# A change to a kernel

A Trainium2 kernel in Tile. Each change is traced through the code before it is run; then its result is given, and at the end why.

## The inputs

From the reference program:

~~~python
D_MODEL = 1024
BATCH = 1
SEQ = 512
DEPTH = 2
GRID_W = 64
CTX_LEN = 256
NORM_EPS = 1e-6
HEAD_DIM = 64
DIFF_HEADS = 4
DIFF_VDIM = 2 * HEAD_DIM
DIFF_WIDTH = DIFF_HEADS * DIFF_VDIM
DIFF_PROJ = 3 * DIFF_WIDTH
DIFF_SUBLN_EPS = 1e-5
Q_BLOCK = 128
ROPE_BASE = 10000.0
ROPE_AXIS_DIM = HEAD_DIM // 2
RWKV_HEADS = 8
RWKV_WIDTH = RWKV_HEADS * HEAD_DIM
DECAY_LORA = 64
ICLR_LORA = 64
GATE_LORA = 128
RWKV_PROJ = 3 * RWKV_WIDTH + DECAY_LORA + ICLR_LORA + GATE_LORA
RWKV_SPLITS = (RWKV_WIDTH, 2 * RWKV_WIDTH, 3 * RWKV_WIDTH, 3 * RWKV_WIDTH + DECAY_LORA, 3 * RWKV_WIDTH + DECAY_LORA + ICLR_LORA)
RWKV_GN_EPS = 64e-5
EVEN_PROJ = DIFF_PROJ + RWKV_PROJ
MIX_WIDTH = DIFF_WIDTH + RWKV_WIDTH
SSM_INNER = 2 * D_MODEL
SSM_HEAD_DIM = 64
SSM_HEADS = SSM_INNER // SSM_HEAD_DIM
SSM_GROUPS = 4
SSM_HEADS_PER_GROUP = SSM_HEADS // SSM_GROUPS
SSM_STATE = 128
SSM_CONV = 5
SSM_CHUNK = 128
SSM_CONV_CH = SSM_INNER + 2 * SSM_GROUPS * SSM_STATE
SSM_NORM_EPS = 1e-5
~~~

The reference program's inputs, by name, type and shape:

~~~text
x: float32 [1, 512, 1024]
c: float32 [1, 1024]
ctx: float32 [1, 256, 1024]
c_ctx: float32 [1024]
ada_w: float32 [2, 1024, 6144]
ada_b: float32 [2, 6144]
norm_mix: float32 [2, 1024]
norm_ffn: float32 [2, 1024]
ev_w_in: float32 [1, 1024, 3328]
ev_w_out: float32 [1, 1024, 1024]
diff_lambda: float32 [1, 4, 64]
diff_subln: float32 [1, 128]
rwkv_mu: float32 [1, 2, 1792]
rwkv_w0: float32 [1, 2, 512]
rwkv_w_up: float32 [1, 2, 64, 512]
rwkv_a0: float32 [1, 2, 512]
rwkv_a_up: float32 [1, 2, 64, 512]
rwkv_g_up: float32 [1, 128, 512]
rwkv_k_k: float32 [1, 512]
rwkv_k_a: float32 [1, 512]
rwkv_r_k: float32 [1, 8, 64]
rwkv_ln_w: float32 [1, 512]
rwkv_ln_b: float32 [1, 512]
ssm_w_in: float32 [1, 1024, 5184]
ssm_conv_w: float32 [1, 5, 3072]
ssm_conv_b: float32 [1, 3072]
ssm_dt_bias: float32 [1, 2, 32]
ssm_a_log: float32 [1, 2, 32]
ssm_d: float32 [1, 32]
ssm_norm_w: float32 [1, 2048]
ssm_w_out: float32 [1, 2048, 1024]
ffn_w_up: float32 [2, 1024, 5632]
ffn_conv_w: float32 [2, 3, 2816]
ffn_conv_b: float32 [2, 2816]
ffn_w_down: float32 [2, 2816, 1024]
final_norm: float32 [1024]
~~~

## The kernel

This version passes the check below. Parts that the changes do not touch are left out, as marked.

~~~python
import math
from contextlib import ExitStack
import numpy as np
import concourse.bass as bass
from concourse import mybir
F32 = mybir.dt.float32
F32R = mybir.dt.float32r
AF = mybir.ActivationFunctionType
ALU = mybir.AluOpType
AX = mybir.AxisListType
PSUM = bass.MemoryType.PSUM
DRAM = bass.MemoryType.DRAM
D = 1024
KD = 8
NCTX = 256
NLAT = 512
T = 768
EVEN = 3328
SSM_IN = 5184
HID = 2816
NH = 22
EPS = 1e-6
CDEC = math.exp(-0.5)
def param_layout():
    cols = {}
    n = 0
    for name, w in (
        ("ada_b", 96), ("norm_mix", 16), ("norm_ffn", 16), ("final_norm", 8),
        ("mu", 28), ("w0", 8), ("a0", 8), ("k_k", 4), ("k_a", 4), ("r_k", 4), ("ln_w", 4), ("ln_b", 4),
        ("subln", 1), ("lamv", 256), ("conv_w", 120), ("conv_b", 24), ("norm_w", 16), ("ffn_cw", 132),
        ("ffn_cb", 44), ("dt_bias", 1), ("a_log", 1), ("d", 16),
    ):
        cols[name] = (n, w)
        n += w
    return cols, n
PCOLS, NPAR = param_layout()
def const_layout():
    cols = {}
    n = 0
    for name, w in (("ident", 128), ("bd", 128), ("mask", 128), ("triu", 128), ("tril", 128), ("rc", 512), ("rs", 512)):
        cols[name] = (n, w)
        n += w
    return cols, n
CCOLS, NCST = const_layout()
def shape_constants():
    p = np.arange(128)
    c = np.zeros((128, NCST), np.float32)
    def put(name, v):
        o, w = CCOLS[name]
        c[:, o:o + w] = v
# ... lines 51 to 53 left out
    s = (p % 64)[:, None]
    put("mask", np.concatenate([s < t[None, :], s <= t[None, :]], axis=1))
    put("triu", p[:, None] <= p[None, :])
    put("tril", p[:, None] >= p[None, :])
    tok = np.arange(NLAT)
    inv = (np.float32(10000.0) ** (-np.arange(0, 32, 2, dtype=np.float32) / np.float32(32))).astype(np.float32)
    pos = np.stack([tok // 64, tok % 64]).astype(np.float32)
    axis = (p // 32) % 2
    ang = (pos[axis] * inv[p % 16][:, None]).astype(np.float32)
    sign = np.where(p % 32 < 16, -1.0, 1.0)[:, None]
    put("rc", np.cos(ang.astype(np.float64)))
    put("rs", sign * np.sin(ang.astype(np.float64)))
    return c
def host_layout(inp):
    f = {k: np.asarray(v) for k, v in inp.items()}
    par = np.zeros((128, NPAR), np.float32)
    def put(name, v):
        o, w = PCOLS[name]
        par[:, o:o + w] = v
    def cols(v):
        return np.ascontiguousarray(v).reshape(-1, 128).T
    for name, key in (
        ("ada_b", "ada_b"), ("norm_mix", "norm_mix"), ("norm_ffn", "norm_ffn"), ("final_norm", "final_norm"),
# ... lines 77 to 83 left out
    put("dt_bias", np.tile(f["ssm_dt_bias"].reshape(64), 2)[:, None])
    put("a_log", np.tile(f["ssm_a_log"].reshape(64), 2)[:, None])
    put("d", np.repeat(f["ssm_d"].reshape(16, 2), 64, axis=1).T)
    allx = np.concatenate([f["ctx"][0], f["x"][0]], axis=0)
    xT = np.ascontiguousarray(allx.reshape(T, KD, 128).transpose(2, 1, 0))
    cT = np.ascontiguousarray(np.stack([f["c"][0], f["c_ctx"]], axis=-1).reshape(KD, 128, 2).transpose(1, 0, 2))
    lora = np.concatenate([f["rwkv_w_up"][0], f["rwkv_a_up"][0]], axis=1).transpose(1, 0, 2)
    return {
        "xT": xT, "cT": cT, "par": par, "cst": shape_constants(),
        "ada_w": f["ada_w"], "ev_w_in": f["ev_w_in"][0], "ev_w_out": f["ev_w_out"][0],
# ... lines 94 to 97 left out
SEG_ALL = ((1, 0, NCTX), (0, NCTX, T))
SEG_LAT = ((0, 0, NLAT),)
def build(tc, a, out, dump=None, stop=None):
    nc = tc.nc
    V, S, G, PE, SY = nc.vector, nc.scalar, nc.gpsimd, nc.tensor, nc.sync
    if dump is None:
        def dump(name, ap):
            return None
    def act(o, i, func, bias=0.0, scale=1.0, **kw):
        S.activation(out=o, in_=i, func=func, bias=bias, scale=scale, **kw)
    def tt(o, x, y, op):
        V.tensor_tensor(out=o, in0=x, in1=y, op=op)
    def ts(o, x, s1, op0, s2=None, op1=None):
        if op1 is None:
            V.tensor_scalar(out=o, in0=x, scalar1=s1, scalar2=None, op0=op0)
        else:
            V.tensor_scalar(out=o, in0=x, scalar1=s1, scalar2=s2, op0=op0, op1=op1)
    def stt(o, x, s, y, op0, op1):
        V.scalar_tensor_tensor(out=o, in0=x, scalar=s, in1=y, op0=op0, op1=op1)
    def split(hi, lo, src):
        act(hi, src, AF.Copy)
        tt(lo, src, hi.bitcast(F32), ALU.subtract)
    MUL, ADD, SUB, MAX, MIN = ALU.mult, ALU.add, ALU.subtract, ALU.max, ALU.min
    with ExitStack() as es:
        cp = es.enter_context(tc.tile_pool(name="cp", bufs=1))
        wp = es.enter_context(tc.tile_pool(name="wp", bufs=3))
        pd = None
        wsp = None
        dr = es.enter_context(tc.tile_pool(name="dr", bufs=1, space=DRAM))
        par = cp.tile([128, NPAR], F32, name="par")
        cst = cp.tile([128, NCST - 1024], F32, name="cst")
        SY.dma_start(out=par, in_=a["par"])
        SY.dma_start(out=cst, in_=a["cst"][:, 0:NCST - 1024])
        def P(name, i=0, n=1):
            o, w = PCOLS[name]
            return par[:, o + i:o + i + n]
        def C(name):
            o, w = CCOLS[name]
            return cst[:, o:o + w]
        ident = C("ident")
        bd = C("bd")
        small = cp.tile([128, 16], F32, name="small")
        V.memset(small[:, 0:1], 1.0)
        ones = small[:, 0:1]
        mod = cp.tile([128, 2, 48, 2], F32, name="mod")
        am = cp.tile([128, 2, 2, 8, 2], F32, name="am")
        cs = cp.tile([128, KD, 32], F32, name="cs")
        V.memset(cs, 0.0)
        ct = cp.tile([128, KD, 2], F32, name="ct")
        SY.dma_start(out=ct, in_=a["cT"])
        act(cs[:, :, 0:2], ct, AF.Silu)
        def wload(src, k, m):
            w = wp.tile([128, 8, 128], F32, tag="ws", name="ws")
            SY.dma_start(out=w[:, 0:k, 0:m], in_=src.rearrange("(k p) m -> p k m", p=128))
            return w[:, 0:k, 0:m]
        def wsplit(src, k):
            w = wload(src, k, 128)
            hi = wsp.tile([128, 8, 128], F32R, tag="wh", name="wh")[:, 0:k, :]
            lo = wsp.tile([128, 8, 128], F32R, tag="wl", name="wl")[:, 0:k, :]
            split(hi, lo, w)
            return hi, lo
        def mm3(ps, whl, xhl, k0, nk, segs, first=True, last=True, xk0=0):
            wh, wl = whl
            xh, xl = xhl
            for k in range(nk):
                for j, (w, x) in enumerate(((wh, xh), (wh, xl), (wl, xh))):
                    for po, lo, hi in segs:
                        PE.matmul(ps[:, po:po + hi - lo], lhsT=w[:, k0 + k, :], rhs=x[:, xk0 + k, lo:hi],
                                  start=(first and k == 0 and j == 0), stop=(last and k == nk - 1 and j == 2))
        DSEG = ((256, 0, NCTX), (512, NCTX, T))
        LSEG = ((512, 0, NLAT),)
        LSEG_OFF = ((512, NCTX, T),)
        def dense_ps():
            return pd.tile([128, 1024], F32, tag="d", name="dps")
        def ada(layer, blocks, pool, tag="t", bufs=2):
            for b0 in range(blocks[0], blocks[1], 4):
                ps = pool.tile([128, 512], F32, tag=tag, name="adaps", bufs=bufs)
                for g in range(4):
                    b = b0 + g
                    w = wload(a["ada_w"][layer][:, b * 128:(b + 1) * 128], KD, 128)
                    for k in range(KD):
                        PE.matmul(ps[32 * g:32 * g + 32, 0:128], lhsT=cs[:, k, :], rhs=w[:, k, :],
                                  start=(k == 0), stop=(k == KD - 1))
                ev = wp.tile([128, 128], F32, tag="adaev", name="adaev", bufs=2)
                act(ev, ps[:, 0:128], AF.Copy)
                PE.transpose(ps[:, 128:256], ev, ident)
                tt(mod[:, layer, b0:b0 + 4, :],
                   ps[:, 128:256].rearrange("p (g c) -> p g c", g=4)[:, :, 0:2],
                   P("ada_b", layer * 48 + b0, 4).unsqueeze(2).to_broadcast([128, 4, 2]), ADD)
        def prep_am(layer, which, pname):
            stt(am[:, layer, which], mod[:, layer, 8 + 24 * which:16 + 24 * which, :], 1.0,
                P(pname, layer * 8, 8).unsqueeze(2).to_broadcast([128, 8, 2]), ADD, MUL)
        def rsqrt_small(v, n):
            w = wp.tile([128, 4, 48], F32, tag="rsq", name="rsq", bufs=2)
            r, t = w[:, 0, 0:n], w[:, 1, 0:n]
            act(r, v, AF.Sqrt)
            V.reciprocal(out=r, in_=r)
            tt(t, r, r, MUL)
            tt(t, t, v, MUL)
            ts(t, t, -0.5, MUL, 1.5, ADD)
            tt(r, r, t, MUL)
            return r
        def bcast_rows(ps, off, r, nt):
            for i in range(nt):
                PE.matmul(ps[:, off + i * 128:off + (i + 1) * 128], lhsT=r[:, i:i + 1].to_broadcast([128, 128]),
                          rhs=ident, start=True, stop=True)
        def bcast_heads(ps, off, r, nt):
            for i in range(nt):
                for e in range(2):
                    PE.matmul(ps[64 * e:64 * e + 64, off + i * 128:off + (i + 1) * 128],
                              lhsT=r[:, 2 * i + e:2 * i + e + 1].to_broadcast([128, 64]), rhs=ident, start=True, stop=True)
        def norm_rows(x, sqf, n, nk, col, scale, eps):
            nt = n // 128
            ps = dense_ps()
            for k in range(nk):
                sq = sqf(k)
                act(sq, x(k), AF.Square)
                for i in range(nt):
                    PE.matmul(ps[:, 16 * i:16 * i + 1], lhsT=sq[:, i * 128:(i + 1) * 128], rhs=col,
                              start=(k == 0 and i == 0), stop=(k == nk - 1 and i == nt - 1))
            v = wp.tile([128, 48], F32, tag="rsv", name="rsv", bufs=2)[:, 0:nt]
            ts(v, ps[:, 0:16 * nt].rearrange("p (i c) -> p i c", c=16)[:, :, 0], scale, MUL, eps, ADD)
            r = rsqrt_small(v, nt)
            bcast_rows(ps, 1024 - n, r, nt)
            return ps[:, 1024 - n:1024]
        def norm_mod(pool, x, h, layer, which, segs, n):
            rs = norm_rows(lambda k: x[:, k, :], lambda k: pool.tile([128, n], F32, tag="sq", name="sq", bufs=2),
                           n, KD, ones, 1.0 / D, EPS)
            hh, hl = h
            for k in range(KD):
                t = pool.tile([128, n], F32, tag="nt", name="nt", bufs=2)
                tt(t, x[:, k, :], rs, MUL)
                for c, lo, hi in segs:
                    act(t[:, lo:hi], t[:, lo:hi], AF.Identity, bias=mod[:, layer, 24 * which + k, c:c + 1],
                        scale=am[:, layer, which, k, c:c + 1])
                split(hh[:, k, :], hl[:, k, :], t)
        xspill = dr.tile([128, KD, T], F32, name="xspill")
        projd = dr.tile([4, 128, 4, T], F32, name="projd")
        attd = dr.tile([128, 4, T], F32, name="attd")
        rwd = dr.tile([128, 4, T], F32, name="rwd")
        with ExitStack() as e0:
            pr0 = e0.enter_context(tc.tile_pool(name="pr0", bufs=1))
            wa = pr0.tile([128, T], F32, name="wa")
            gs = pr0.tile([128, T], F32, name="gs")
            with ExitStack() as e1:
                pd = e1.enter_context(tc.tile_pool(name="pd", bufs=3, space=PSUM))
                wsp = e1.enter_context(tc.tile_pool(name="wsp", bufs=2))
                p0 = e1.enter_context(tc.tile_pool(name="p0", bufs=1))
                pp = e1.enter_context(tc.tile_pool(name="pp", bufs=2, space=PSUM))
                hh = p0.tile([128, KD, T], F32R, name="hh")
                hl = p0.tile([128, KD, T], F32R, name="hl")
                with tc.tile_pool(name="px", bufs=1) as px:
                    x = px.tile([128, KD, T], F32, name="x")
                    SY.dma_start(out=x, in_=a["xT"])
                    ada(0, (0, 16), pp)
                    prep_am(0, 0, "norm_mix")
                    norm_mod(px, x, (hh, hl), 0, 0, SEG_ALL, T)
# ... lines 255 to 257 left out
                if stop == "h0":
                    return
                hs = (hh, hl)
                p0 = e1.enter_context(tc.tile_pool(name="p0b", bufs=1))
                rot = p0.tile([128, 1024], F32, name="rot")
                SY.dma_start(out=rot, in_=a["cst"][:, NCST - 1024:NCST])
                NS = ((256, 0, 512), (512, 0, 256))
                lam = p0.tile([128, 8], F32, name="lam")
                lv = p0.tile([128, 2, 64], F32, name="lv")
                lsrc = P("lamv", 0, 256).rearrange("p (a b c) -> p a b c", a=2, b=2)
                tt(lv, lsrc[:, :, 0, :], lsrc[:, :, 1, :], MUL)
                V.reduce_sum(out=lam[:, 0:2], in_=lv, axis=AX.X)
                act(lam[:, 2:4], lam[:, 0:2], AF.Exp)
                tt(lam[:, 4:5], lam[:, 3:4], lam[:, 2:3], SUB)
                lam_init = 0.8 - 0.6 * math.exp(0.0)
                ts(lam[:, 5:6], lam[:, 4:5], -lam_init, ADD)
                nlam = lam[:, 5:6]
                subw = p0.tile([128, 1], F32, name="subw")
                ts(subw, P("subln"), 1.0 - lam_init, MUL)
                ot = p0.tile([128, 4, T], F32, name="ot")
                def proj0(m, base):
                    ps = dense_ps()
                    w = wsplit(a["ev_w_in"][:, base + m * 128:base + (m + 1) * 128], KD)
                    mm3(ps, w, hs, 0, KD, DSEG)
                    return ps
                def rope(ps, nm):
                    o = p0.tile([128, T], F32, tag=nm, name=nm, bufs=2)
                    act(o[:, 0:NCTX], ps[:, 256:512], AF.Copy)
                    sh = p0.tile([128, NLAT], F32, tag="rsh", name="rsh", bufs=1)
                    V.stream_shuffle(sh, ps[:, 512:1024], [(i + 16) % 32 for i in range(32)])
                    tt(o[:, NCTX:T], ps[:, 512:1024], rot[:, 0:512], MUL)
                    tt(sh, sh, rot[:, 512:1024], MUL)
                    tt(o[:, NCTX:T], o[:, NCTX:T], sh, ADD)
                    return o
                def tr_evac(src_cols, hi, lo):
                    n = len(src_cols)
                    ps = pp.tile([128, 512], F32, tag="t", name="tps", bufs=2)
                    for i, sc in enumerate(src_cols):
                        PE.transpose(ps[:, i * 128:(i + 1) * 128], sc, ident)
                    v = ps[:, 0:n * 128].rearrange("p (n c) -> p n c", c=128)
                    split(hi, lo, v)
                def softmax_units(qT, kT, q0, nq, nk, vbase, aTh, aTl):
                    st = p0.tile([128, 8], F32, tag="st", name="st", bufs=2)
                    pr = p0.tile([128, 2, T], F32, tag="pr", name="pr", bufs=1)
                    sps = [dense_ps(), dense_ps()]
                    for c in range(0, nk, 512):
                        w = min(nk - c, 512)
                        for m in range(2):
                            r = slice(64 * m, 64 * m + 64)
                            PE.matmul(sps[m][:, c:c + w], lhsT=qT[r, q0:q0 + 128], rhs=kT[r, c:c + w], start=True, stop=True)
                    for m in range(2):
                        V.reduce_max(out=st[:, m:m + 1], in_=sps[m][:, 0:nk], axis=AX.X)
                    ts(st[:, 2:4], st[:, 0:2], -0.125, MUL)
                    for m in range(2):
                        act(pr[:, m, 0:nk], sps[m][:, 0:nk], AF.Exp, bias=st[:, 2 + m:3 + m], scale=0.125,
                            accum_out=st[:, 4 + m:5 + m])
                    V.reciprocal(out=st[:, 6:8], in_=st[:, 4:6])
                    tt(st[:, 7:8], st[:, 7:8], nlam, MUL)
                    aa = p0.tile([128, T], F32, tag="aa", name="aa", bufs=2)
                    ts(aa[:, 0:nk], pr[:, 1, 0:nk], st[:, 7:8], MUL)
                    stt(aa[:, 0:nk], pr[:, 0, 0:nk], st[:, 6:7], aa[:, 0:nk], MUL, ADD)
                    for k0 in range(0, nk // 128, 4):
                        k1 = min(k0 + 4, nk // 128)
                        tr_evac([aa[:, kk * 128:(kk + 1) * 128] for kk in range(k0, k1)],
                                aTh[:, k0:k1, nq * 128:(nq + 1) * 128], aTl[:, k0:k1, nq * 128:(nq + 1) * 128])
                def attention(h, qT, kT, vT):
                    vh = p0.tile([128, 6, 128], F32R, tag="vh", name="vh", bufs=1)
                    vl = p0.tile([128, 6, 128], F32R, tag="vl", name="vl", bufs=1)
                    for k0, k1 in ((0, 4), (4, 6)):
                        tr_evac([vT[:, kk * 128:(kk + 1) * 128] for kk in range(k0, k1)], vh[:, k0:k1, :], vl[:, k0:k1, :])
                    for q0, nqt, nk, o0 in ((0, 2, 256, 0), (256, 4, T, 256)):
                        aTh = p0.tile([128, 6, 512], F32R, tag="aTh", name="aTh", bufs=1)
                        aTl = p0.tile([128, 6, 512], F32R, tag="aTl", name="aTl", bufs=1)
                        for qq in range(nqt):
                            softmax_units(qT, kT, q0 + qq * 128, qq, nk, 0, aTh, aTl)
                        po = pp.tile([128, 512], F32, tag="t", name="tps", bufs=2)
                        n = nqt * 128
                        for kk in range(nk // 128):
                            for j, (w, xx) in enumerate(((vh, aTh), (vh, aTl), (vl, aTh))):
                                PE.matmul(po[:, 0:n], lhsT=w[:, kk, :], rhs=xx[:, kk, 0:n],
                                          start=(kk == 0 and j == 0), stop=(kk == nk // 128 - 1 and j == 2))
                        act(ot[:, h, o0:o0 + n], po[:, 0:n], AF.Copy)
                for h in range(4):
                    ps = proj0(8 + h, 0)
                    vT = p0.tile([128, T], F32, tag="vT", name="vT", bufs=1)
                    act(vT, ps[:, 256:1024], AF.Copy)
                    kT = rope(proj0(4 + h, 0), "kT")
                    qT = rope(proj0(h, 0), "qT")
                    dump("q%d" % h, qT)
                    dump("k%d" % h, kT)
                    attention(h, qT, kT, vT)
                for h in range(4):
                    rs = norm_rows(lambda k: ot[:, h, :], lambda k: p0.tile([128, T], F32, tag="sqa", name="sqa", bufs=1),
# ... lines 351 to 354 left out
                muc = p0.tile([128, 14], F32, name="muc")
                tt(muc, P("mu", 0, 14), P("mu", 14, 14), ADD)
                ts(muc, muc, -1.0, MUL, 1.0, ADD)
                def tshift(j):
                    ps = proj0(j, 1536)
                    o = p0.tile([128, T], F32, tag="tsh", name="tsh", bufs=3)
                    act(o, ps[:, 256:1024], AF.Copy, scale=muc[:, j:j + 1])
                    for lo, hi in ((0, NCTX), (NCTX, T)):
                        stt(o[:, lo + 1:hi], ps[:, 256 + lo:256 + hi - 1], P("mu", j), o[:, lo + 1:hi], MUL, ADD)
                        stt(o[:, lo:hi - 1], ps[:, 256 + lo + 1:256 + hi], P("mu", 14 + j), o[:, lo:hi - 1], MUL, ADD)
                    return o
                o = tshift(12)
                act(wa[0:64, :], o[0:64, :], AF.Tanh)
                act(wa[64:128, :], o[64:128, :], AF.Copy)
                o = tshift(13)
                act(gs, o, AF.Tanh, scale=0.5)
                ts(gs, gs, 0.5, MUL, 0.5, ADD)
                for j in (4, 5, 6, 7, 0, 1, 2, 3, 8, 9, 10, 11):
# ... lines 373 to 375 left out
                    if q == 1:
                        kr = p0.tile([128, T], F32, tag="kr", name="kr", bufs=1)
                        act(kr, o, AF.Copy, scale=P("k_k", j % 4))
                        sq = p0.tile([128, T], F32, tag="sqa", name="sqa", bufs=1)
                        act(sq, kr, AF.Square)
                        ps = dense_ps()
                        for i in range(6):
                            PE.matmul(ps[:, 2 * i:2 * i + 2], lhsT=sq[:, i * 128:(i + 1) * 128], rhs=bd[:, ::64],
                                      start=(i == 0), stop=(i == 5))
                        v = wp.tile([128, 48], F32, tag="rsv", name="rsv", bufs=2)[:, 0:12]
# ... lines 386 to 390 left out
                if stop == "att":
                    dump("pb", projd)
                    return
            with ExitStack() as e2:
                pw = e2.enter_context(tc.tile_pool(name="pw", bufs=1))
                pq = e2.enter_context(tc.tile_pool(name="pq", bufs=2, space=PSUM))
                lora = pw.tile([128, 2, 512], F32, name="lora")
                SY.dma_start(out=lora, in_=a["lora"])
                gup = pw.tile([128, 512], F32, name="gup")
                SY.dma_start(out=gup, in_=a["g_up"])
                hb = pw.tile([128, 24], F32, name="hb")
# ... lines 402 to 405 left out
                bdr = pw.tile([128, 4, 128], F32, name="bdr")
                bdm = pw.tile([128, 128], F32, name="bdm")
# ... lines 408 to 410 left out
                rmask = pw.tile([128, 1024], F32, name="rmask")
# ... lines 412 to 414 left out
                HALF = ((0, slice(0, 64), slice(64, 128)), (1, slice(64, 128), slice(0, 64)))
                def load_slice(q, t0, nm):
                    t = pw.tile([128, 4, 256], F32, tag=nm, name=nm, bufs=1)
                    SY.dma_start(out=t, in_=projd[q, :, :, t0:t0 + 256])
                    return t
                state = [None, None]
                kds, yts = {}, {}
                first = {}
                for gi in range(3):
                    chunks = {}
                    mt = pw.tile([128, 32, 64], F32, tag="mt", name="mt", bufs=1)
                    for d in range(2):
# ... lines 427 to 434 left out
                        sg = pw.tile([128, 4, 256], F32, tag="sg", name="sg", bufs=1)
                        ta = pw.tile([128, 4, 256], F32, tag="ta", name="ta", bufs=1)
                        for m2 in range(2):
                            zp = pq.tile([128, 2, 256], F32, tag="za", name="za")
                            ap_ = pq.tile([128, 2, 256], F32, tag="za", name="za")
                            for mm in range(2):
                                m = 2 * m2 + mm
                                PE.matmul(zp[:, mm, :], lhsT=lora[0:64, d, m * 128:(m + 1) * 128], rhs=wv[0:64, :],
                                          start=True, stop=True)
                                PE.matmul(ap_[:, mm, :], lhsT=lora[64:128, d, m * 128:(m + 1) * 128], rhs=wv[64:128, :],
                                          start=True, stop=True)
                            for mm in range(2):
                                m = 2 * m2 + mm
                                act(sg[:, m, :], zp[:, mm, :], AF.Tanh, bias=hb[:, 4 * d + m:4 * d + m + 1], scale=0.5)
                                act(ta[:, m, :], ap_[:, mm, :], AF.Tanh, bias=hb[:, 8 + 4 * d + m:9 + 4 * d + m], scale=0.5)
                        sgf = sg.rearrange("p m t -> p (m t)")
                        ts(sgf, sgf, 0.5, MUL, 0.5, ADD)
                        V.tensor_tensor_scan(out=sgf, data0=rmask, data1=sgf, initial=0.0, op0=MUL, op1=ADD)
                        wx = pw.tile([128, 4, 4, 65], F32, tag="wx", name="wx", bufs=1)
                        V.memset(wx[:, :, :, 0:1], 1.0)
                        act(wx[:, :, :, 1:65], sg.rearrange("p m (c t) -> p m c t", t=64), AF.Exp, scale=-CDEC)
                        act(sg, sg, AF.Exp, scale=CDEC)
                        kd = pw.tile([128, 4, 256], F32, tag="kd", name="kd", bufs=1)
                        for m in range(4):
# ... lines 459 to 463 left out
                        if t0 not in kds:
                            kds[t0] = pw.tile([128, 4, 256], F32, tag="kds", name="kds", bufs=2)
# ... lines 466 to 468 left out
                        g1 = pw.tile([128, 4, 4, 2, 64], F32, tag="g1", name="g1", bufs=1)
                        for par_, own, oth in HALF:
                            for src, slot in ((ta, par_), (kd, 1 - par_)):
                                tt(g1[own, :, :, slot, :].rearrange("p m c t -> p (m c) t"),
                                   src[own].rearrange("p m (c t) -> p (m c) t", t=64),
                                   sg[own].rearrange("p m (c t) -> p (m c) t", t=64), MUL)
                        vs_ = load_slice(2, t0, "slv")
                        if d == 1:
                            vr = pw.tile([128, 4, 256], F32, tag="vr", name="vr", bufs=1)
                            act(vr, vs_[:, :, ::-1], AF.Copy)
                        else:
                            vr = vs_
                        for c in range(4):
                            ck = {}
                            chunks[d, c] = ck
                            cs_ = slice(c * 64, c * 64 + 64)
                            z = pw.tile([128, 4, 2, 128], F32, tag="z", name="z", bufs=8)
                            for par_, own, oth in HALF:
                                tt(z[own, :, par_, 0:64], kkv[own, :, cs_], wx[own, :, c, 0:64], MUL)
                                tt(z[own, :, par_, 64:128], rv[own, :, cs_], wx[own, :, c, 1:65], MUL)
                            wc = pw.tile([128, 4], F32, tag="wc", name="wc", bufs=8)
                            V.tensor_copy(wc, wx[:, :, c, 64])
                            ar = pw.tile([128, 4, 64], F32, tag="ar", name="ar", bufs=8)
                            gp = [pq.tile([128, 4, 128], F32, tag="g", name="g") for _ in range(2)]
                            for m in range(4):
                                for par_, own, oth in HALF:
                                    PE.matmul(gp[par_][:, m, :],
                                              lhsT=g1[own, m, c].rearrange("p s t -> p (s t)"),
                                              rhs=z[own, m, par_, :], start=True, stop=True)
                            u0 = d * 16 + c * 4
                            for par_, own, oth in HALF:
                                p_ = gp[par_]
                                tt(mt[own, u0:u0 + 4, :], p_[own, :, 0:64],
# ... lines 502 to 506 left out
                            kb = pw.tile([128, 4, 128], F32, tag="kb", name="kb", bufs=8)
                            tp = pq.tile([128, 4, 128], F32, tag="g", name="g")
# ... lines 509 to 511 left out
                            vv = pw.tile([128, 4, 2, 64], F32, tag="vv", name="vv", bufs=8)
                            ck.update(z=z, wc=wc, ar=ar, kb=kb, vv=vv, t0=t0)
                            if c % 2 == 1:
                                tp = pq.tile([128, 4, 128], F32, tag="g", name="g")
# ... lines 516 to 520 left out
                    dd = pw.tile([128, 32, 32], F32, tag="dd", name="dd", bufs=1)
                    dt_ = pw.tile([128, 32, 32], F32, tag="dt", name="dt", bufs=1)
                    xt = pw.tile([128, 32, 64], F32, tag="xt", name="xt", bufs=1)
# ... lines 524 to 534 left out
                    x1 = pw.tile([128, 32, 32], F32, tag="x1", name="x1", bufs=1)
# ... lines 536 to 541 left out
                    for st_ in range(2):
                        for u2 in range(2):
                            mp = pq.tile([128, 16, 32], F32, tag="g", name="g")
# ... lines 545 to 559 left out
                    for c in range(4):
                        for d in range(2):
# ... lines 562 to 572 left out
                            rp = pq.tile([128, 4, 64], F32, tag="c", name="c", bufs=3)
# ... lines 574 to 576 left out
                            rh = pw.tile([128, 4, 64], F32, tag="rh", name="rh", bufs=2)
                            act(rh, rp, AF.Copy)
                            yp = pq.tile([128, 4, 64], F32, tag="c", name="c", bufs=3)
# ... lines 580 to 583 left out
                            up = pq.tile([128, 4, 64], F32, tag="c", name="c", bufs=3)
# ... lines 585 to 589 left out
                            sp = pq.tile([128, 4, 64], F32, tag="c", name="c", bufs=3)
# ... lines 591 to 596 left out
                            nst = pw.tile([128, 4, 64], F32, tag="st%d" % d, name="st", bufs=2)
# ... lines 598 to 603 left out
                            if t0 not in yts:
                                yts[t0] = pw.tile([128, 4, 256], F32, tag="yt", name="yt", bufs=2)
# ... lines 606 to 613 left out
                    for t0 in ((0,), (), (256, 512))[gi]:
# ... lines 615 to 619 left out
                        for m2 in range(2):
                            ms = slice(2 * m2, 2 * m2 + 2)
                            ps = pq.tile([128, 2, 256], F32, tag="g", name="g")
# ... lines 623 to 625 left out
                            ps = pq.tile([128, 2, 256], F32, tag="g", name="g")
# ... lines 627 to 629 left out
                        sq = pw.tile([128, 4, 256], F32, tag="sg", name="sg", bufs=1)
                        act(sq, y, AF.Square)
                        ps = pq.tile([128, 512], F32, tag="g", name="g")
# ... lines 633 to 637 left out
                        v = wp.tile([128, 48], F32, tag="rsv", name="rsv", bufs=2)[:, 0:16]
                        ts(v, ps[:, 0:16], 1.0 / 64, MUL, 64e-5, ADD)
                        r = rsqrt_small(v, 16)
                        for m2 in range(2):
                            ms = slice(2 * m2, 2 * m2 + 2)
                            ps = pq.tile([128, 2, 256], F32, tag="g", name="g")
# ... lines 644 to 654 left out
                            ps = pq.tile([128, 2, 256], F32, tag="g", name="g")
# ... lines 656 to 665 left out
                if stop == "rwkv":
                    dump("rw", rwd)
                    dump("mod", mod)
                    return
        def residual(x, ps, layer, gidx, m, segs, off):
            for c, lo, hi in segs:
                stt(x[:, m, lo:hi], ps[:, off + lo:off + hi], mod[:, layer, gidx * 8 + m, c:c + 1], x[:, m, lo:hi], MUL, ADD)
        def ffn(layer, x, segs, n, msegs, pool):
            off = 1024 - n
            hh = pool.tile([128, KD, n], F32R, name="fhh")
            hl = pool.tile([128, KD, n], F32R, name="fhl")
# ... lines 677 to 679 left out
            def upj(col):
                ps = dense_ps()
                mm3(ps, wsplit(up[:, col * 128:(col + 1) * 128], KD), (hh, hl), 0, KD, msegs)
                return ps
            for j0, j1 in ((0, 8), (8, 16), (16, 22)):
                acts = []
                for j in range(j0, j1):
                    ps = upj(NH + j)
                    t = pool.tile([128, n], F32, tag="fg", name="fg", bufs=2)
# ... lines 689 to 696 left out
                    ah = pool.tile([128, n], F32R, tag="ah", name="ah", bufs=12)
                    al = pool.tile([128, n], F32R, tag="al", name="al", bufs=12)
# ... lines 699 to 707 left out
        def load_split(pool, dst, k, src, n):
            f = pool.tile([128, n], F32, tag="lsp", name="lsp", bufs=3)
            SY.dma_start(out=f, in_=src)
            split(dst[0][:, k, :], dst[1][:, k, :], f)
        with ExitStack() as e3:
            pxr = e3.enter_context(tc.tile_pool(name="pxr", bufs=1, side="right"))
            x = pxr.tile([128, KD, T], F32, name="x0")
            SY.dma_start(out=x, in_=a["xT"])
            with ExitStack() as e:
                pd = e.enter_context(tc.tile_pool(name="pd1", bufs=3, space=PSUM))
                wsp = e.enter_context(tc.tile_pool(name="wsp1", bufs=2))
                pm = e.enter_context(tc.tile_pool(name="pm", bufs=1))
                mix = (pm.tile([128, KD, T], F32R, name="mh"), pm.tile([128, KD, T], F32R, name="ml"))
# ... lines 721 to 727 left out
            with ExitStack() as e:
                pd = e.enter_context(tc.tile_pool(name="pd2", bufs=4, space=PSUM))
                wsp = e.enter_context(tc.tile_pool(name="wsp2", bufs=2))
                pf = e.enter_context(tc.tile_pool(name="pf", bufs=1))
# ... lines 732 to 735 left out
            gyd = dr.tile([16, 128, NLAT], F32, name="gyd")
            SY.dma_start(out=xspill, in_=x)
            with ExitStack() as e:
                pd = e.enter_context(tc.tile_pool(name="pd3", bufs=2, space=PSUM))
                ps_ = e.enter_context(tc.tile_pool(name="ps3", bufs=4, space=PSUM))
                wsp = e.enter_context(tc.tile_pool(name="wsp3", bufs=2))
                ph = e.enter_context(tc.tile_pool(name="ph", bufs=1))
                h1 = (ph.tile([128, KD, T], F32R, name="h1h"), ph.tile([128, KD, T], F32R, name="h1l"))
                with tc.tile_pool(name="pn", bufs=1) as pn:
                    norm_mod(pn, x, h1, 1, 0, SEG_ALL, T)
                e3.close()
                def sps(w=512):
                    return ps_.tile([128, 512], F32, tag="s", name="sps")[:, 0:w]
                def proj1(c0, msegs):
                    ps = dense_ps()
                    mm3(ps, wsplit(a["ssm_w_in"][:, c0:c0 + 128], KD), h1, 0, KD, msegs)
                    return ps
                pm = e.enter_context(tc.tile_pool(name="pm1", bufs=1))
                ch = pm.tile([128, NLAT], F32R, name="ch")
                eh = pm.tile([128, NLAT], F32R, name="eh")
                nbt = pm.tile([128, 4, 64], F32, name="nbt")
                wdt = pm.tile([128, 6, 64], F32, name="wdt")
                dec = pm.tile([128, 4, 64], F32, name="dec")
                i2 = pm.tile([128, 64], F32R, name="i2")
                idr = pm.tile([128, 128], F32R, name="idr")
                mneg = pm.tile([128, 2, 4, 128], F32R, name="mneg")
                tt(i2, ident[:, 0:64], ident[:, 64:128], ADD)
                act(idr, ident, AF.Copy)
                BIG = 2.0 ** 100
                for d, nm in ((0, "triu"), (1, "tril")):
                    ts(mneg[:, d], C(nm).unsqueeze(1).to_broadcast([128, 4, 128]), BIG, MUL, -BIG, ADD)
                R = slice(64, 128)
                RF, RB = slice(64, 96), slice(96, 128)
                with tc.tile_pool(name="pt", bufs=1) as pt:
                    def tl(nm):
                        return pt.tile([128, T], F32, name=nm)[R]
# ... lines 772 to 794 left out
                    na = pt.tile([128, 1], F32, name="na")
# ... lines 796 to 799 left out
                    rm = pt.tile([128, T], F32, name="rm")
# ... lines 801 to 805 left out
                    cum = pt.tile([128, T], F32, name="cum")
                    daf = pt.tile([128, T], F32, name="daf")
# ... lines 808 to 812 left out
                    wtt = pt.tile([128, T], F32, name="wtt")
# ... lines 814 to 818 left out
                    ec = pt.tile([128, NLAT], F32, name="ec")
                    act(ec[R], cl, AF.Exp)
                    for dst, src in ((ch, cl), (eh, ec[R])):
                        hi_ = pt.tile([128, NLAT], F32R, tag="hi_", name="hi_", bufs=1)
# ... lines 823 to 825 left out
                    et = pt.tile([128, 4], F32, name="et")
                    act(et[RF], ec[RF, 127::128], AF.Copy)
                    act(et[RB], ec[RB, 0::128], AF.Copy)
                    dg = pt.tile([128, 4, 64], F32, name="dg")
                    onm = pt.tile([128, 128], F32, name="onm")
# ... lines 831 to 844 left out
                pm = e.enter_context(tc.tile_pool(name="pm2", bufs=1))
                def conv1(ps, ci, segs, off, o):
                    n = o.shape[-1]
                    cw = [P("conv_w", i * 24 + ci) for i in range(5)]
                    act(o, ps[:, off:1024], AF.Identity, bias=P("conv_b", ci), scale=cw[2])
                    for _, lo, hi in segs:
                        for i in (0, 1, 3, 4):
                            s_ = i - 2
                            a0, a1 = lo + max(0, -s_), hi - max(0, s_)
                            stt(o[:, a0:a1], ps[:, off + a0 + s_:off + a1 + s_], cw[i], o[:, a0:a1], MUL, ADD)
                    act(o, o, AF.Silu)
                def to_tok(dst, src, nt):
                    for i0 in range(0, nt, 4):
                        i1 = min(nt, i0 + 4)
                        ps = sps()
                        for i in range(i0, i1):
                            PE.transpose(ps[:, (i - i0) * 128:(i - i0 + 1) * 128], src[:, i * 128:(i + 1) * 128], ident)
                        act(dst[:, i0:i1, :], ps[:, 0:(i1 - i0) * 128].rearrange("p (n c) -> p n c", c=128), AF.Copy)
                for g in range(4):
                    bf = pm.tile([128, T], F32, tag="bf", name="bf")
                    conv1(proj1(4096 + g * 128, DSEG), 16 + g, SEG_ALL, 256, bf)
                    bt = pm.tile([128, 6, 128], F32, tag="bt", name="bt")
                    to_tok(bt, bf, 6)
                    cf = pm.tile([128, NLAT], F32, tag="cf", name="cf", bufs=2)
                    conv1(proj1(4608 + g * 128, LSEG_OFF), 20 + g, SEG_LAT, 512, cf)
                    cb = pm.tile([128, NLAT], F32, tag="cb", name="cb")
# ... lines 871 to 875 left out
                    xt_ = pm.tile([128, 6, 512], F32, tag="xt", name="xt", bufs=2)
                    xf = []
                    for j in range(4):
                        o = pm.tile([128, T], F32, tag="xf", name="xf", bufs=4)
# ... lines 880 to 883 left out
                    for j in range(4):
                        o = pm.tile([128, NLAT], F32, tag="sz", name="sz", bufs=5)
# ... lines 886 to 889 left out
                    for d in range(2):
                        hs0 = slice(d * 32 + 8 * g, d * 32 + 8 * g + 8)
                        def xw_of(tt_):
                            xw = pm.tile([128, 512], F32, tag="xw", name="xw", bufs=2)
                            tt(xw.rearrange("p (h q) -> p h q", h=8), xt_[:, tt_, :].rearrange("p (h q) -> p h q", h=8),
                               wdt[:, tt_, hs0].unsqueeze(2).to_broadcast([128, 8, 64]), MUL)
                            return xw
# ... lines 897 to 900 left out
                        hc = pm.tile([128, 512], F32, tag="hst", name="hst", bufs=9)
                        act(hc, ps, AF.Copy)
                        hst[d][order[0]] = hc
                        for n_ in range(3):
# ... lines 905 to 907 left out
                            hn = pm.tile([128, 512], F32, tag="hst", name="hst", bufs=9)
# ... lines 909 to 914 left out
                    for j in range(4):
                        yb = ps_.tile([128, 512], F32, tag="y", name="y", bufs=1) if False else None
                        mms = []
                        for e_ in range(2):
                            hd = 8 * g + 2 * j + e_
                            ex = []
                            for d in range(2):
# ... lines 922 to 925 left out
                                x_ = pm.tile([128, 512], F32, tag="ex", name="ex", bufs=3)
# ... lines 927 to 930 left out
                            m_ = pm.tile([128, 512], F32, tag="m_", name="m_", bufs=2)
# ... lines 932 to 934 left out
                        t1 = pm.tile([128, 512], F32, tag="t1", name="t1", bufs=2)
                        t2 = pm.tile([128, 512], F32, tag="t2", name="t2", bufs=1)
                        for d, t_ in ((0, t1), (1, t2)):
                            ix = d * 32 + 8 * g + 2 * j
                            sel = pm.tile([128, 2, 64], F32R, tag="sel", name="sel", bufs=2)
# ... lines 940 to 957 left out
                        gt = pm.tile([128, 512], F32, tag="gy", name="gy", bufs=5)
# ... lines 959 to 961 left out
                    for j in range(4):
                        sq = pm.tile([128, 512], F32, tag="t2", name="t2", bufs=1)
# ... lines 964 to 967 left out
                    v = wp.tile([128, 48], F32, tag="rsv", name="rsv", bufs=2)[:, 0:4]
# ... lines 969 to 977 left out
        with ExitStack() as e3:
            pxr = e3.enter_context(tc.tile_pool(name="pxr1", bufs=1, side="right"))
            x = pxr.tile([128, KD, NLAT], F32, name="x1")
            SY.dma_start(out=x, in_=xspill[:, :, NCTX:T])
            with ExitStack() as e:
                pd = e.enter_context(tc.tile_pool(name="pd4", bufs=3, space=PSUM))
                wsp = e.enter_context(tc.tile_pool(name="wsp4", bufs=2))
                pm = e.enter_context(tc.tile_pool(name="pm4", bufs=1))
                mix = (pm.tile([128, 16, NLAT], F32R, name="mh1"), pm.tile([128, 16, NLAT], F32R, name="ml1"))
# ... lines 987 to 995 left out
            with ExitStack() as e:
                pd = e.enter_context(tc.tile_pool(name="pd5", bufs=4, space=PSUM))
                wsp = e.enter_context(tc.tile_pool(name="wsp5", bufs=2))
                pf = e.enter_context(tc.tile_pool(name="pf1", bufs=1))
                ffn(1, x, SEG_LAT, NLAT, LSEG, pf)
                rs = norm_rows(lambda k: x[:, k, :], lambda k: pf.tile([128, NLAT], F32, tag="sq", name="sq", bufs=2),
                               NLAT, KD, ones, 1.0 / D, EPS)
                for k in range(KD):
                    o = pf.tile([128, NLAT], F32, tag="nt", name="nt", bufs=2)
                    stt(o, x[:, k, :], P("final_norm", k), rs, MUL, MUL)
                    SY.dma_start(out=out[:, k, :], in_=o)
_OUT = (128, KD, NLAT)
def kernel(**inputs):
# ... lines 1009 to 1013 left out
    aps = {k[3:]: nc.dram_tensor(k, v.shape, mybir.dt.from_np(v.dtype), kind="ExternalInput").ap() for k, v in arrays.items()}
    out = nc.dram_tensor("out_0", _OUT, F32, kind="ExternalOutput").ap()
# ... lines 1016 to 1021 left out
~~~

## The check

Each version is built for the chip and then run in the instruction-level simulator with its race detector on. The run must end, and the outputs must be finite and agree with the reference within bounds. A version can fail by a data race, a semaphore race, a deadlock, NaN or inf, wrong values, a read of memory that it has not written, or a refusal by the build. The simulator fills memory that was never written with NaN and refuses most reads of bytes that still belong to an earlier tile. Tile gives a tile its slot at its first write; tiles of one tag take their slots in the order in which the code first writes them, while other ready work may be reordered; a deadlock over slots is found when the kernel is built.

## Change 1, to the kernel above

~~~diff
--- before.py
+++ after.py
@@ -117,6 +117,7 @@
     def split(hi, lo, src):
         act(hi, src, AF.Copy)
         tt(lo, src, hi.bitcast(F32), ALU.subtract)
+    HALF = ((0, slice(0, 64), slice(64, 128)), (1, slice(64, 128), slice(0, 64)))
     MUL, ADD, SUB, MAX, MIN = ALU.mult, ALU.add, ALU.subtract, ALU.max, ALU.min
     with ExitStack() as es:
         cp = es.enter_context(tc.tile_pool(name="cp", bufs=1))
@@ -169,7 +170,7 @@
         LSEG_OFF = ((512, NCTX, T),)
         def dense_ps():
             return pd.tile([128, 1024], F32, tag="d", name="dps")
-        def ada(layer, blocks, pool, tag="t", bufs=2):
+        def ada(layer, blocks, pool, tag="t", bufs=1):
             for b0 in range(blocks[0], blocks[1], 4):
                 ps = pool.tile([128, 512], F32, tag=tag, name="adaps", bufs=bufs)
                 for g in range(4):
@@ -240,7 +241,7 @@
             wa = pr0.tile([128, T], F32, name="wa")
             gs = pr0.tile([128, T], F32, name="gs")
             with ExitStack() as e1:
-                pd = e1.enter_context(tc.tile_pool(name="pd", bufs=3, space=PSUM))
+                pd = e1.enter_context(tc.tile_pool(name="pd", bufs=2, space=PSUM))
                 wsp = e1.enter_context(tc.tile_pool(name="wsp", bufs=2))
                 p0 = e1.enter_context(tc.tile_pool(name="p0", bufs=1))
                 pp = e1.enter_context(tc.tile_pool(name="pp", bufs=2, space=PSUM))
@@ -291,25 +292,43 @@
                     return o
                 def tr_evac(src_cols, hi, lo):
                     n = len(src_cols)
-                    ps = pp.tile([128, 512], F32, tag="t", name="tps", bufs=2)
+                    ps = pp.tile([128, 512], F32, tag="t", name="tps", bufs=1)
                     for i, sc in enumerate(src_cols):
                         PE.transpose(ps[:, i * 128:(i + 1) * 128], sc, ident)
                     v = ps[:, 0:n * 128].rearrange("p (n c) -> p n c", c=128)
                     split(hi, lo, v)
-                def softmax_units(qT, kT, q0, nq, nk, vbase, aTh, aTl):
+                def stack_q(qT):
+                    qs = [p0.tile([128, T], F32R, tag="qs%d" % m, name="qs") for m in range(2)]
+                    for m, own, oth in HALF:
+                        act(qs[m][own], qT[own], AF.Copy)
+                        tt(qs[m][oth], qT[own], qs[m][own].bitcast(F32), SUB)
+                    return qs
+                def stack_k(kT):
+                    ka = [p0.tile([128, T], F32R, tag="ka%d" % m, name="ka") for m in range(2)]
+                    kl = p0.tile([128, T], F32R, tag="kl", name="kl")
+                    for m, own, oth in HALF:
+                        act(ka[m][own], kT[own], AF.Copy)
+                        act(ka[m][oth], kT[own], AF.Copy)
+                        tt(kl[own], kT[own], ka[m][own].bitcast(F32), SUB)
+                    return ka, kl
+                def softmax_units(qs, ks, q0, nq, nk, vbase, aTh, aTl):
+                    ka, kl = ks
                     st = p0.tile([128, 8], F32, tag="st", name="st", bufs=2)
                     pr = p0.tile([128, 2, T], F32, tag="pr", name="pr", bufs=1)
-                    sps = [dense_ps(), dense_ps()]
-                    for c in range(0, nk, 512):
-                        w = min(nk - c, 512)
-                        for m in range(2):
-                            r = slice(64 * m, 64 * m + 64)
-                            PE.matmul(sps[m][:, c:c + w], lhsT=qT[r, q0:q0 + 128], rhs=kT[r, c:c + w], start=True, stop=True)
-                    for m in range(2):
-                        V.reduce_max(out=st[:, m:m + 1], in_=sps[m][:, 0:nk], axis=AX.X)
+                    s = pp.tile([128, 1536], F32, tag="s", name="s", bufs=1)
+                    for m, own, oth in HALF:
+                        off = m * nk
+                        c = 0
+                        while c < nk:
+                            w = min(nk - c, 512 - (off + c) % 512)
+                            o_ = s[:, off + c:off + c + w]
+                            PE.matmul(o_, lhsT=qs[m][:, q0:q0 + 128], rhs=ka[m][:, c:c + w], start=True, stop=False)
+                            PE.matmul(o_, lhsT=qs[m][own, q0:q0 + 128], rhs=kl[own, c:c + w], start=False, stop=True)
+                            c += w
+                    V.reduce_max(out=st[:, 0:2], in_=s[:, 0:2 * nk].rearrange("p (m k) -> p m k", m=2), axis=AX.X)
                     ts(st[:, 2:4], st[:, 0:2], -0.125, MUL)
                     for m in range(2):
-                        act(pr[:, m, 0:nk], sps[m][:, 0:nk], AF.Exp, bias=st[:, 2 + m:3 + m], scale=0.125,
+                        act(pr[:, m, 0:nk], s[:, m * nk:(m + 1) * nk], AF.Exp, bias=st[:, 2 + m:3 + m], scale=0.125,
                             accum_out=st[:, 4 + m:5 + m])
                     V.reciprocal(out=st[:, 6:8], in_=st[:, 4:6])
                     tt(st[:, 7:8], st[:, 7:8], nlam, MUL)
@@ -320,7 +339,7 @@
                         k1 = min(k0 + 4, nk // 128)
                         tr_evac([aa[:, kk * 128:(kk + 1) * 128] for kk in range(k0, k1)],
                                 aTh[:, k0:k1, nq * 128:(nq + 1) * 128], aTl[:, k0:k1, nq * 128:(nq + 1) * 128])
-                def attention(h, qT, kT, vT):
+                def attention(h, qs, ks, vT):
                     vh = p0.tile([128, 6, 128], F32R, tag="vh", name="vh", bufs=1)
                     vl = p0.tile([128, 6, 128], F32R, tag="vl", name="vl", bufs=1)
                     for k0, k1 in ((0, 4), (4, 6)):
@@ -329,8 +348,8 @@
                         aTh = p0.tile([128, 6, 512], F32R, tag="aTh", name="aTh", bufs=1)
                         aTl = p0.tile([128, 6, 512], F32R, tag="aTl", name="aTl", bufs=1)
                         for qq in range(nqt):
-                            softmax_units(qT, kT, q0 + qq * 128, qq, nk, 0, aTh, aTl)
-                        po = pp.tile([128, 512], F32, tag="t", name="tps", bufs=2)
+                            softmax_units(qs, ks, q0 + qq * 128, qq, nk, 0, aTh, aTl)
+                        po = pp.tile([128, 512], F32, tag="t", name="tps", bufs=1)
                         n = nqt * 128
                         for kk in range(nk // 128):
                             for j, (w, xx) in enumerate(((vh, aTh), (vh, aTl), (vl, aTh))):
@@ -345,7 +364,7 @@
                     qT = rope(proj0(h, 0), "qT")
                     dump("q%d" % h, qT)
                     dump("k%d" % h, kT)
-                    attention(h, qT, kT, vT)
+                    attention(h, stack_q(qT), stack_k(kT), vT)
                 for h in range(4):
                     rs = norm_rows(lambda k: ot[:, h, :], lambda k: p0.tile([128, T], F32, tag="sqa", name="sqa", bufs=1),
                                    T, 1, ones, 1.0 / 128, 1e-5)
@@ -412,7 +431,6 @@
                 V.memset(rmask, 1.0)
                 V.memset(rmask.rearrange("p (c t) -> p c t", t=64)[:, :, 0:1], 0.0)
                 mask = C("mask")
-                HALF = ((0, slice(0, 64), slice(64, 128)), (1, slice(64, 128), slice(0, 64)))
                 def load_slice(q, t0, nm):
                     t = pw.tile([128, 4, 256], F32, tag=nm, name=nm, bufs=1)
                     SY.dma_start(out=t, in_=projd[q, :, :, t0:t0 + 256])
~~~

### Trace

1. Hunks in order.
- `HALF` moves to the top of `build`: (0, 0:64, 64:128), (1, 64:128, 0:64).
- `ada` default `bufs` 2→1 (tag "t").
- `pd` bufs 3→2 (tag "d", [128,1024] fp32).
- `tr_evac` tag "t" bufs 2→1.
- New `stack_q`: F32R tiles qs0, qs1, [128,768], pool p0b.
- New `stack_k`: F32R tiles ka0, ka1, kl, [128,768].
- `softmax_units`: scores go to one PSUM tile `s` [128,1536], tag "s", bufs 1, two matmuls per chunk, one `reduce_max`, Exp reads `s`.
- `attention` signature; `po` tag "t" bufs 1; call passes `stack_q(qT), stack_k(kT)`.
- Old `HALF` line removed.

2. `HALF`: is it bound before use? The only assignment is now at the top of `build`, above `stack_q` and above the RWKV block. Both see the same tuples.

3. PSUM space. "d": 4 KiB = 2 banks × 2 = 4. "t": 1 bank × 1. "s": 6 KiB = 3 banks × 1. Total 8 of 8 banks, as the old 6 + 2. All printed users of "t" in `pp` (`adaps`, both `tps`) say bufs=1. Other `ada` calls are in lines left out; their pools and tags cannot be seen.

4. Slot cycles with fewer slots. `ada`: each `ps` is written, read by `act(ev…)`, rewritten at 128:256, read by `tt(mod…)`; the next trip waits only on those. `attention`: `po` is first written after the last `tr_evac` of the group, whose readers (`split`) need nothing from `po`. `po`'s reader `act(ot…)` needs nothing later. Tag "d": `proj0` for v, k, q each has readers that need only that tile; `norm_rows` holds one tile. `s` readers (`reduce_max`, Exp) precede the next `s`. qs/ka/kl of head h+1 wait for the score matmuls of head h, which do not depend on h+1. No cycle forms in the printed lines.

5. SBUF. New: 5 × 768 × 4 = 15,360 B per partition. Live in e1:
- cp: NPAR = 813 → 3,252; cst 2,560; small 64; mod 768; am 256; cs 1,024; ct 64 → about 8,000.
- wp: ws 12,288; adaev 1,024; rsq 1,536; rsv 384 → 15,232.
- pr0 6,144; wsp 16,384; hh+hl 49,152.
- p0b printed: rot 4,096; lam/lv/subw/muc about 700; ot 12,288; kT, qT 12,288; rsh 2,048; st 64; pr 6,144; aa 6,144; vh+vl 6,144; aTh+aTl 24,576; vT 3,072; sqa 3,072; tsh 9,216; kr 3,072 → about 92,900, plus 15,360 = 108,300.
Sum about 203,200 B against about 208 KiB = 212,992 B. The margin is near 9.5 KiB; tiles in lines 351–354, 373–375 and 386–390 are left out and could consume it.

6. Chunk loop by hand. nk=256: m=0, off 0, w 256, columns 0:256 (bank 0). m=1, off 256, w = min(256, 256), columns 256:512 (bank 0). nk=768: m=0: 0:512 (bank 0), then c=512, w=256, 512:768 (bank 1). m=1: off 768, w = 512 − 256 = 256, 768:1024 (bank 1); c=256, off+c = 1024, w 512, 1024:1536 (bank 2). No output crosses a bank, and every column read (0:2·nk) is written.

7. Written-bits. Does a `start=True` break an open group? Each pair closes before the next starts. The m=1 start in a shared bank clears the bits over m=0's columns, but the Trainium skill, "PSUM — Partial Sum Buffer", states that only bits are cleared and the data stays readable. No later matmul adds to m=0's columns. The second matmul of a pair finds its bits set by the first, over all 128 output partitions.

8. Values. First matmul, K=128: rows own give q_hi·k_hi, rows oth give q_lo·k_hi, since `ka[m][oth]` holds `kT[own]` rounded. The second adds q_hi·k_lo from `kl[own]`. That is the three-term scheme of `mm3`. Writers before first read: `qs[m]` and `ka[m]` both halves, `kl` half 0:64 at m=0 and 64:128 at m=1. `st[:, 0:2]` takes one max per m from the `p m k` view. Exp slices `m*nk:(m+1)*nk` match `off`. The arithmetic holds.

9. Partition-shifted operands. `tt(qs[m][oth], qT[own], qs[m][own].bitcast(F32), SUB)`: both SBUF inputs start at the same partition (0, then 64), so the hang and the refusal for two inputs in different quadrants do not apply; only the output is shifted by 64. `act(ka[m][oth], kT[own], AF.Copy)` shifts by 64 on ScalarE. Each operand takes its partitions from its own dim 0 and starts on a quadrant boundary. Whether the builder accepts the ScalarE shift: the Trainium skill does not say. Same-engine neighbours: `act` then `tt` reading the hi half overlap through tile accesses that Tile tracks; `act` after `act` writes disjoint halves, which do not overlap.

10. TensorE neighbours. Each bank now receives a K=128 matmul on all rows, then a K=64 matmul whose operands start at partition 0 (m=0) or 64 (m=1), which is a row tile. The old code kept the two row tiles apart: `sps = [dense_ps(), dense_ps()]`. Are two different row tiles now writing one bank? Bank 0 at nk=256, in order: A full array → 0:256; B rows 0:64 → 0:256; C full → 256:512; D rows 64:128 → 256:512. B and D are different row tiles of one tiling mode, both writing bank 0 on all four quadrants. Bank 1 at nk=768 repeats this: rows 0:64 → 512:768, rows 64:128 → 768:1024.

11. What orders B and D? Both sit on TensorE in one tile, on disjoint columns, so no data dependency joins them, and Tile gives two TensorE instructions queue order only, which it holds insufficient across row tiles; its rule is one PSUM tile per row tile. The Trainium skill, "PSUM — Partial Sum Buffer", quotes that different row tiles cannot access one bank at once and that software must synchronise them, and reports error 1004 for such pairs. Against this, C lies between them, uses all rows, and the Trainium skill, "TensorE: Matmul & The Clock Gate", states that matmuls start and end in program order. That gives B ending before C ends and D starting after C starts; it does not state that D starts after B ends. No semaphore stands between B and D. A and B, and C and D, also differ in row extent in one bank. The suspicion stays open.

12. Weighing. Banks fit exactly, values and coverage close, no slot cycle appears. Build-time risks (SBUF margin of about 9.5 KiB, F32R row-tile matmul, shifted ScalarE write) rest on unseen lines or builder behaviour and are only possible. The printed lines do show rows 0:64 and rows 64:128 writing one bank with no wait, first at head 0, q0=0, nk=256, bank 0 of `s`. The intervening full-array matmul may order them in practice, which leaves a real chance of passing. The forecast is a PSUM bank conflict flagged by the race detector.

Verdict before the run: it fails with a data race (chance of passing: 36 in 100).

### Result

The version failed with a data race.

~~~text
PsumBankConflict: PSUM bank conflict (core 0): PE WRITE(s_643) and the earlier PE WRITE(s_643) both use PSUM bank 5, partitions 0-31, and nothing orders them: the earlier instruction is PE instruction #375 and engine PE is only synchronized with PE instructions through #360. PSUM collision: two Tensor Engine matmuls from different row tiles (stationary operands at SBUF partitions 0 and 64, tiling mode 64x128) write the same PSUM bank quadrant (partitions 0-127 and 0-127) without ordering. The PE array runs different row tiles of one tiling mode concurrently; on trn2 this is NRT error 1004 (PSUM_COLLISION) at 4 or more fp32 columns per matmul and silently wrong sums at 1-2 columns.
Prior Instruction I-645 :  PE Matmult out=[dt.float32@s_643_set:[[1536, 128], [1, 256]]] in=[dt.float32r@kl_618_set:[[768, 64], [1, 256]], dt.float32r@qs_610_set:[[768, 64], [1, 128]]] start_tensor_calc=False stop_tensor_calc=True tile_size=(64, 128) tile_position=(0, 0) 
Current Instruction I-647 :  PE Matmult out=[dt.float32@s_643_set+256:[[1536, 128], [1, 256]]] in=[dt.float32r@kl_618_set+49152:[[768, 64], [1, 256]], dt.float32r@qs_611_set+49152:[[768, 64], [1, 128]]] start_tensor_calc=False stop_tensor_calc=True tile_size=(64, 128) tile_position=(64, 0)  update:S[PE_49]+=21
~~~

## Trying a fix

Steps 10 and 11 found this: I-645 is `kl` rows 0:64 at tile position (0, 0), I-647 rows 64:128 at (64, 0), both in bank 5 of `s_643`. A repair must give the `kl` product one full-height tile, since eight banks leave no room to separate them.

~~~diff
--- before.py
+++ after.py
@@ -306,9 +306,10 @@
                 def stack_k(kT):
                     ka = [p0.tile([128, T], F32R, tag="ka%d" % m, name="ka") for m in range(2)]
-                    kl = p0.tile([128, T], F32R, tag="kl", name="kl")
+                    kl = [p0.tile([128, T], F32R, tag="kl%d" % m, name="kl") for m in range(2)]
                     for m, own, oth in HALF:
                         act(ka[m][own], kT[own], AF.Copy)
                         act(ka[m][oth], kT[own], AF.Copy)
-                        tt(kl[own], kT[own], ka[m][own].bitcast(F32), SUB)
+                        tt(kl[m][own], kT[own], ka[m][own].bitcast(F32), SUB)
+                        tt(kl[m][oth], kT[own], ka[m][own].bitcast(F32), SUB)
                     return ka, kl
                 def softmax_units(qs, ks, q0, nq, nk, vbase, aTh, aTl):
@@ -324,5 +325,5 @@
                             o_ = s[:, off + c:off + c + w]
                             PE.matmul(o_, lhsT=qs[m][:, q0:q0 + 128], rhs=ka[m][:, c:c + w], start=True, stop=False)
-                            PE.matmul(o_, lhsT=qs[m][own, q0:q0 + 128], rhs=kl[own, c:c + w], start=False, stop=True)
+                            PE.matmul(o_, lhsT=qs[m][:, q0:q0 + 128], rhs=kl[m][:, c:c + w], start=False, stop=True)
                             c += w
                     V.reduce_max(out=st[:, 0:2], in_=s[:, 0:2 * nk].rearrange("p (m k) -> p m k", m=2), axis=AX.X)
~~~

Every matmul into `s` now spans 128 rows, so no two row tiles share a bank. The other half adds q_lo·k_lo, a true term of the product, so the values stay correct. The second `kl` tile costs 3,072 bytes per partition, cutting the estimated margin from about 9.5 to 6.5 KiB. Left-out tiles could exceed that, and a later fault could still be hidden, but passing is more likely. Chance of passing: 86 in 100.

The patched version passed the check.

The patched version passed, so the build took the sixth [128, 768] tile and the values held; it was not run on a chip. The patch cures the fault and gives up 3,072 B. "A repair must" and "eight banks leave no room" are too strong: with `pd` at `bufs=1`, two score tiles of two banks each would need 2 + 1 + 4 = 7 banks, which no run tested.

## Why change 1 failed

What decides the case is a rule for row tiles: different row tiles of one tiling mode must not write one PSUM bank quadrant at once, and software must synchronise them. It comes from the message and from the PSUM page cited in step 11. Tile gives these two TensorE matmuls queue order only, so no wait stands between them. `sps = [dense_ps(), dense_ps()]` protected the earlier kernel, with one PSUM tile per row tile.

Both sources give error 1004 on trn2 for such a pair at 4 or more columns. Whether the full-array matmul issued between the two keeps them apart on a chip was not tested.

The trace in hindsight. Steps 10 and 11 decided it, naming the pair "B and D" and the first place, nk=256.

Step 5 is false in "NPAR = 813 → 3,252": the widths sum to 811, or 3,244 B. The total of about 203,200 B stands. Step 9 is false in listing "`act` then `tt`" among same-engine neighbours: `act` runs on ScalarE and `tt` on VectorE, so that pair crosses engines. Tile tracks it all the same.

Settled: the build accepted the SBUF total, the F32R row-tile matmuls and the shifted ScalarE write (steps 5, 9, 12), and found no slot cycle (step 4). The checker does not count the intervening matmul as ordering. Step 11's side doubt, "A and B, and C and D", was not reported, and the patched version lacks those mixed pairs. Steps 3 and 5 rested partly on left-out lines.

To carry over. When a change merges PSUM outputs into one tile, map each matmul's columns to banks and note the start partition of its operands. Two matmuls from different row tiles of one tiling mode that land in one bank and in a common 32-partition quadrant, with only queue order between them, need separate banks or quadrants, a wait or an explicit drain between them, or one shared row tile, such as a full 128-row contraction.
